# A change to a kernel

A Trainium2 kernel in Tile for eight cores. Each change is traced through the code before it is run; then its result is given, and at the end why.

## The reference

~~~python
import jax, jax.numpy as jnp
from jax import lax
import numpy as np
D_MODEL = 2048
BATCH = 1
SEQ = 256
DEPTH = 1
D_MIX = D_MODEL
D_FOX = D_MIX // 2
D_HGRN = D_MIX - D_FOX
FOX_HEADS = 8
FOX_HEAD_DIM = D_FOX // FOX_HEADS
HGRN_EXPAND = 128
HGRN_HEADS = D_HGRN // HGRN_EXPAND
HGRN_DV = D_HGRN // HGRN_HEADS
D_FF = 5632
CONV_WIDTH = 3
PLE_DIM = 256
Q_BLOCK = 128
CHUNK = 64
EPS = 1e-6
OFF_FOX_K = D_FOX
OFF_FOX_V = 2 * D_FOX
OFF_FOX_F = 3 * D_FOX
OFF_HG_Q = OFF_FOX_F + FOX_HEADS
OFF_HG_F = OFF_HG_Q + D_HGRN
OFF_HG_I = OFF_HG_F + D_HGRN
OFF_HG_G = OFF_HG_I + D_HGRN
N_IN = OFF_HG_G + D_HGRN
kernel_name = 'fox_hgrn2_parallel_hybrid_block'
def rms_norm(x, g):
    xf = x.astype(jnp.float32)
    y = xf * lax.rsqrt(jnp.mean(xf * xf, axis=-1, keepdims=True) + EPS)
    return (y * g.astype(jnp.float32)).astype(x.dtype)
def forgetting_attention(q, k, v, f_logit):
    b, s, h, dh = q.shape
    scale = dh ** -0.5
    c = jnp.cumsum(jax.nn.log_sigmoid(f_logit.astype(jnp.float32)), axis=1).transpose(0, 2, 1)
    qh = q.transpose(0, 2, 1, 3)
    kh = k.transpose(0, 2, 1, 3)
    vh = v.transpose(0, 2, 1, 3)
    outs = []
    for blk in range(s // Q_BLOCK):
        q0 = blk * Q_BLOCK
        q1 = q0 + Q_BLOCK
        logits = jnp.einsum('bhqd,bhkd->bhqk', qh[:, :, q0:q1], kh[:, :, :q1]).astype(jnp.float32) * scale
        logits = logits + c[:, :, q0:q1, None] - c[:, :, None, :q1]
        causal = (q0 + jnp.arange(Q_BLOCK))[:, None] >= jnp.arange(q1)[None, :]
        probs = jax.nn.softmax(jnp.where(causal, logits, -jnp.inf), axis=-1)
        outs.append(jnp.einsum('bhqk,bhkd->bhqd', probs.astype(v.dtype), vh[:, :, :q1]))
    o = jnp.concatenate(outs, axis=2)
    return o.transpose(0, 2, 1, 3).reshape(b, s, h * dh)
def hgrn2_recurrence(q, k, v, log_f):
    b, s, h, dk = q.shape
    dv = v.shape[-1]
    n = s // CHUNK
    def to_chunks(t):
        return t.astype(jnp.float32).reshape(b, n, CHUNK, h, t.shape[-1]).transpose(1, 0, 3, 2, 4)
    tri = jnp.arange(CHUNK)[:, None] >= jnp.arange(CHUNK)[None, :]
    def step(state, xs):
        qc, kc, vc, gc = xs
        cum = jnp.cumsum(gc, axis=2)
        o_inter = jnp.einsum('bhtk,bhkv->bhtv', qc * jnp.exp(cum), state)
        rel = jnp.where(tri[:, :, None], cum[:, :, :, None, :] - cum[:, :, None, :, :], -jnp.inf)
        scores = jnp.einsum('bhtk,bhsk,bhtsk->bhts', qc, kc, jnp.exp(rel))
        o_intra = jnp.einsum('bhts,bhsv->bhtv', scores, vc)
        last = cum[:, :, -1:, :]
        new_state = jnp.exp(last[:, :, 0, :])[..., None] * state + jnp.einsum('bhsk,bhsv->bhkv', kc * jnp.exp(last - cum), vc)
        return new_state, o_inter + o_intra
    state0 = jnp.zeros((b, h, dk, dv), jnp.float32)
    _, o = lax.scan(step, state0, (to_chunks(q), to_chunks(k), to_chunks(v), to_chunks(log_f)))
    return o.transpose(1, 0, 3, 2, 4).reshape(b, s, h, dv).astype(q.dtype)
def hgrn_lower_bounds(w_lb):
    cum = jnp.cumsum(jax.nn.softmax(w_lb.astype(jnp.float32), axis=0), axis=0)
    return cum - cum[0:1]
def token_mixer(h, w_in, b_f, lb, g_o, w_out):
    b, s, _ = h.shape
    z = h @ w_in
    fox_shape = (b, s, FOX_HEADS, FOX_HEAD_DIM)
    q_a = z[..., :OFF_FOX_K].reshape(fox_shape)
    k_a = z[..., OFF_FOX_K:OFF_FOX_V].reshape(fox_shape)
    v_a = z[..., OFF_FOX_V:OFF_FOX_F].reshape(fox_shape)
    f_a = z[..., OFF_FOX_F:OFF_HG_Q] + b_f
    y_fox = forgetting_attention(q_a, k_a, v_a, f_a)
    hg_shape = (b, s, HGRN_HEADS, HGRN_EXPAND)
    hv_shape = (b, s, HGRN_HEADS, HGRN_DV)
    q_b = z[..., OFF_HG_Q:OFF_HG_F]
    f_b = z[..., OFF_HG_F:OFF_HG_I].astype(jnp.float32)
    i_b = z[..., OFF_HG_I:OFF_HG_G]
    g_b = z[..., OFF_HG_G:]
    log_f = jnp.logaddexp(jnp.log(lb), jnp.log1p(-lb) + jax.nn.log_sigmoid(f_b))
    k_b = (1.0 - lb) * jax.nn.sigmoid(-f_b)
    o_b = hgrn2_recurrence(q_b.reshape(hg_shape), k_b.reshape(hg_shape), i_b.reshape(hv_shape), log_f.reshape(hg_shape))
    o_b = rms_norm(o_b, g_o) * jax.nn.silu(g_b.reshape(hv_shape))
    y = jnp.concatenate([y_fox, o_b.reshape(b, s, D_HGRN)], axis=-1)
    return y @ w_out
def conv_ffn(h, w_up, conv_w, conv_b, w_down):
    s = h.shape[1]
    u = h @ w_up
    u_pad = jnp.pad(u, ((0, 0), (CONV_WIDTH - 1, 0), (0, 0)))
    u = sum(conv_w[j] * u_pad[:, j:j + s] for j in range(CONV_WIDTH)) + conv_b
    gate, up = jnp.split(u, 2, axis=-1)
    return (jax.nn.silu(gate) * up) @ w_down
def setup_float32(seed: int = 0) -> dict:
    key = jax.random.key(0)
    ks = jax.random.split(key, 20)
    f32 = jnp.float32
    def nrm(k, shape, fan_in):
        return jax.random.normal(k, shape, f32) * fan_in ** -0.5
    def gain(k, shape):
        return 1.0 + 0.01 * jax.random.normal(k, shape, f32)
    return {
        'x': jax.random.normal(ks[0], (BATCH, SEQ, D_MODEL), f32),
        'p': jax.random.normal(ks[1], (DEPTH, BATCH, SEQ, PLE_DIM), f32),
        'g_mix_pre': gain(ks[2], (DEPTH, D_MODEL)),
        'w_in': nrm(ks[3], (DEPTH, D_MODEL, N_IN), D_MODEL),
        'b_fox_f': jax.random.uniform(ks[4], (DEPTH, FOX_HEADS), f32, minval=1.0, maxval=4.0),
        'w_hgrn_lb': 0.1 * jax.random.normal(ks[5], (DEPTH, D_HGRN), f32),
        'g_hgrn_out': gain(ks[6], (DEPTH, HGRN_DV)),
        'w_out': nrm(ks[7], (DEPTH, D_MIX, D_MODEL), D_MIX),
        'g_mix_post': gain(ks[8], (DEPTH, D_MODEL)),
        'g_ffn_pre': gain(ks[9], (DEPTH, D_MODEL)),
        'w_up': nrm(ks[10], (DEPTH, D_MODEL, 2 * D_FF), D_MODEL),
        'conv_w': nrm(ks[11], (DEPTH, CONV_WIDTH, 2 * D_FF), CONV_WIDTH),
        'conv_b': 0.01 * jax.random.normal(ks[12], (DEPTH, 2 * D_FF), f32),
        'w_down': nrm(ks[13], (DEPTH, D_FF, D_MODEL), D_FF),
        'g_ffn_post': gain(ks[14], (DEPTH, D_MODEL)),
        'g_ple_in': gain(ks[15], (DEPTH, D_MODEL)),
        'w_ple_gate': nrm(ks[16], (DEPTH, D_MODEL, D_MODEL), D_MODEL),
        'w_ple_proj': nrm(ks[17], (DEPTH, PLE_DIM, D_MODEL), PLE_DIM),
        'g_ple_post': gain(ks[18], (DEPTH, D_MODEL)),
    }
def reference_float32(x, p, g_mix_pre, w_in, b_fox_f, w_hgrn_lb, g_hgrn_out, w_out, g_mix_post,
              g_ffn_pre, w_up, conv_w, conv_b, w_down, g_ffn_post,
              g_ple_in, w_ple_gate, w_ple_proj, g_ple_post):
    lbs = hgrn_lower_bounds(w_hgrn_lb)
    h = x
    for i in range(DEPTH):
        mix = token_mixer(rms_norm(h, g_mix_pre[i]), w_in[i], b_fox_f[i], lbs[i], g_hgrn_out[i], w_out[i])
        h = h + rms_norm(mix, g_mix_post[i])
        ff = conv_ffn(rms_norm(h, g_ffn_pre[i]), w_up[i], conv_w[i], conv_b[i], w_down[i])
        h = h + rms_norm(ff, g_ffn_post[i])
        e = p[i] @ w_ple_proj[i]
        gate = jax.nn.sigmoid(rms_norm(h, g_ple_in[i]) @ w_ple_gate[i])
        h = h + rms_norm(e * gate, g_ple_post[i])
    return h
_drawn_inputs = setup_float32
def setup_float32(seed=0):
    import zlib
    import numpy as np
    out = dict(_drawn_inputs(seed))
    spreads = {}
    factors = {'g_mix_pre': 3.495,
     'g_hgrn_out': 34.377,
     'g_mix_post': 35.768,
     'g_ffn_pre': 40.4,
     'conv_b': 41.867,
     'g_ffn_post': 184.293,
     'g_ple_in': 175.018,
     'g_ple_post': 200.0}
    for name, (base, spread) in spreads.items():
        noise = np.random.default_rng([zlib.crc32(name.encode()), seed]).standard_normal(out[name].shape)
        drawn = base * np.exp(spread * noise) if base else spread * noise
        out[name] = __import__('jax').numpy.asarray(drawn.astype(out[name].dtype))
    for name, factor in factors.items():
        out[name] = (out[name] * factor).astype(out[name].dtype)
    return out
def setup_inputs():
    return {k: jnp.asarray(v).astype(jnp.bfloat16) for k, v in setup_float32(0).items()}
def reference(**inputs):
    out = reference_float32(**{k: v.astype(jnp.float32) for k, v in inputs.items()})
    return jax.tree.map(lambda v: v.astype(jnp.bfloat16), out)
~~~

## The kernel

This version passes the check below. Parts that the changes do not touch are left out, as marked.

~~~python
import numpy as np
import concourse.bass as bass
from concourse import mybir
from concourse.libnrt import PhysicalAddress, get_dma_mask_from_physical, logical_to_physical_core_id
ACTF = mybir.ActivationFunctionType
ALU = mybir.AluOpType
AX = mybir.AxisListType
BF = mybir.dt.bfloat16
HF = mybir.dt.float16
F32 = mybir.dt.float32
EPS = 1e-6
D = 2048
G8 = [list(range(8))]
HS = (64, 32, 16, 8, 4, 2, 1)
def input_shard_spec():
    a = ("core_a", "core_b", "hbm")
    c = ("hbm", "core_a", "core_b")
    return {
        "x": (None, None, "hbm"),
        "w_in": (None, "hbm", None),
        "g_mix_pre": (None, "hbm"),
        "w_out": (None, None, c),
# ... lines 23 to 31 left out
def _constants():
# ... lines 33 to 43 left out
        cols.append(same & (s32 % (2 * h) < h) & (t32 % (2 * h) >= h))
    cols.append(s32 == t32)
    cols.append(np.where(s < t, -1e30, 0.0))
    return np.concatenate(cols, axis=1).astype(mybir.dt.np(BF))
def kernel(tc, ins, outs):
    nc = tc.nc
    pid = nc.sync.partition_id()
    E = mybir.EngineType
    with (
        tc.sbuf_pool(name="sb", bufs=1) as sb,
        tc.sbuf_pool(name="wk", bufs=2) as wk,
        tc.psum_pool(name="ps", bufs=1) as pp,
        tc.manual_schedule(engines={E.PE, E.Activation, E.DVE, E.Pool, E.SP}),
    ):
        _body(tc, nc, ins, outs, pid, sb, wk, pp)
def _body(tc, nc, ins, outs, pid, sb, wk, pp):
    act, vec, pool, pe, sp = nc.scalar, nc.vector, nc.gpsimd, nc.tensor, nc.sync
    share = {"fs00": "Yh0", "fs01": "Yf0", "fs10": "Yh1", "fs11": "Yf1", "fr00": "w_k", "fr01": "w_hg",
             "fr10": "w_v", "fr11": "x", "HP0": "w_hf", "HP1": "w_hq", "ZG0": "EK", "ZG1": "EQ", "HB0": "w_q", "HB1": "w_if", "HG": "EB",  "w_mx": "hT",
             "w_g": "w_o", "aT0": "prod", "uc0": "cst", "cb0": "snd0", "cb1": "snd1", "cb2": "snd2",
             "mg_m0": "r_hf", "mg_m1": "r_hq", "h_m0": "gg", "h_m1": "ge", "mg_f0": "r_k", "mg_f1": "r_hg",
             "h_f0": "r_v", "h_f1": "r_if", "t_z0": "gs", "t_z1": "ro", "u_z0": "r_q", "u_z1": "rB", "z0": "zt", "z1": "ab",
             "t_q": "t_hq", "t_k": "t_hq", "t_hg": "t_hq"}
    def S(name, shape, dt=BF):
        return sb.tile(shape, dt, name=name, tag=share.get(name, name))
    def W(name, shape, dt=BF):
        return wk.tile(shape, dt, name=name)
    def P(bank, name, shape, dt=F32):
        return pp.tile(shape, dt, name=name, tag=f"b{bank}")
    def mm(out, lhsT, rhs, start, stop):
        return pe.matmul(out, lhsT, rhs, start=start, stop=stop, skip_group_check=True)
    def after(inst, other):
        tc.add_manual_dep(inst.ins, other.ins.name,
                          mybir.DependencyInfo(mybir.DependencyClass.Sync, mybir.DependencyReason.DATA),
                          reason="placed by hand")
    slot_of = [(j % 4) * 2 + j // 4 for j in range(8)]
    epst = S("epst", [128, 1], F32)
    vec.memset(epst[:], EPS)
    def rsqrt(out, ssum, n):
        act.activation(out, ssum, ACTF.Ln, scale=1.0 / n, bias=epst[:])
        act.activation(out, out, ACTF.Exp, scale=-0.5)
    pair = pid // 2
    x = S("x", [128, 2, 1024])
    xsrc = ins["x"][0].rearrange("(a p) f -> p a f", p=128)
# ... lines 88 to 90 left out
    gv = S("gv", [13, 128])
    sp.dma_start(out=gv[0:8, :], in_=ins["g_mix_pre"][0].rearrange("(k f) -> k f", f=128))
    const = nc.inline_tensor(_constants(), name="mix_consts")
    cst = S("cst", list(const.shape))
    c_seg = cst[:, 0:1024]
    c_pre = cst[:, 1024:1152]
    c_msk = cst[:, 1152:1344]
    c_cau = cst[:, 1344:1472]
    win = ins["w_in"][0].rearrange("(kt p) n -> p kt n", p=128)
    def load_in(name, off, gate=None, n=256):
        t = S(name, [128, 8, n])
        d = sp.dma_start(out=t[:, :, 0:256], in_=win[:, :, bass.ds(pair * 256 + off, 256)])
        if gate is not None:
            after(d, gate)
        return t
    w_hf = load_in("w_hf", 4104)
    w_hq = load_in("w_hq", 3080)
    mine = {e: e.partition_id() % 2 for e in (act, vec)}
    other = {e: (e.partition_id() + 1) % 2 for e in (act, vec)}
# ... lines 110 to 122 left out
    def warm(bank, n):
        pw = P(bank, "pwarm", [128, 256])
        for _ in range(n):
            mm(pw[:], c_one, onec[:], True, True)
    AT = S("AT", [128, 2, 128], HF)
# ... lines 128 to 131 left out
    H = [S(f"H{b}", [128, 8, 256], HF) for b in range(2)]
    fs = [[S(f"fs{b}{p}", [128, 8, 128]) for p in range(2)] for b in range(2)]
    def gather(cc, sem, dst, src):
        inc = cc.remote_dma_broadcast_einops(dst, src, remote_sem=sem, repeat="R p f -> S p R f")
        cc.wait_inc(sem, inc, acquire=[dst])
    names = ("ss", "hf", "hq", "if", "q", "k", "hg", "v")
    width = {"ss": 2, "if": 258}
    recv = {n: S("r_" + n, [128, width.get(n, 256)], F32) for n in names}
    flat = [t[:] for t in Yh + Yf] + [STm[0][:], STm[1][:], H[0][:], H[1][:]] + [recv[n][:] for n in names]
    with tc.collective(replica_groups=G8, shared_outs=flat, sems=len(flat)) as cc:
        def sendbuf(n):
            w = width.get(n, 256)
            return sb.tile([128, w], F32, name="s_" + n, tag=f"snd{names.index(n) % 3}")
        def swap(n, src):
            sem = cc.sems[8 + names.index(n)]
            for arm in tc.SwitchCoreId([mybir.EngineType.Pool], n=128):
                dst = logical_to_physical_core_id(arm.logical ^ 1, arm.node_id_4, trn_type="TRN2")
                pa = PhysicalAddress.from_phys(dst)
                cc.remote_dma(recv[n][:], src[:], remote_sem=sem, pid=pa.pnc, routing_id=pa.rid,
                              dma_engine_mask=get_dma_mask_from_physical(arm.pa.phys, dst))
            cc.wait_inc(sem, 16, acquire=[recv[n][:]])
        ss = S("ss", [128, 2, 2], F32)
        s0 = S("s0", [128, 2], F32)
        rx = S("rx", [128, 2], F32)
        warm(5, 9)
        pg = P(6, "pg", [128, 8], BF)
        pe.transpose(pg[:], gv[0:8, :], ident[0:8, 0:8])
        gT = S("gT", [128, 8], F32)
        hT_ = S("hT", [128, 8, 256], HF)
        hT = [hT_[:, k, :] for k in range(8)]
        ptx = [P(g, f"ptx{g}", [128, 4, 128], BF) for g in range(4)]
        def evac(g):
            a, k0 = g // 2, 4 * (g % 2)
            o = hT_[:, k0 : k0 + 4, 128 * a : 128 * a + 128]
            if g != 1:
                vec.tensor_tensor(o, ptx[g][:], gT[:, k0 : k0 + 4].unsqueeze(2).to_broadcast([128, 4, 128]), ALU.mult)
            else:
                for k in range(4):
                    act.activation(o[:, k, :], ptx[g][:, k, :], ACTF.Copy, scale=gT[:, k0 + k : k0 + k + 1])
        for a in range(2):
            for kt in range(8):
                pe.transpose(ptx[2 * a + kt // 4][:, kt % 4, :], x[:, a, 128 * kt : 128 * kt + 128], ident[:])
        def square(a):
            ja = S(f"ja{a}", [128, 512])
            jv = S(f"jv{a}", [128, 512])
            act.activation(ja[:], x[:, a, 0:512], ACTF.Square, accum_out=ss[:, a, 0:1])
            return vec.scalar_tensor_tensor(jv[:], x[:, a, 512:1024], 1.0, x[:, a, 512:1024], ALU.mult, ALU.mult,
                                            accum_out=ss[:, a, 1:2])
        sq = square(0)
        vec.tensor_copy(gT[:], pg[:])
# ... lines 182 to 186 left out
        sso = sendbuf("ss")
        vec.tensor_tensor(sso[:], ss[:, :, 0], ss[:, :, 1], ALU.add)
        swap("ss", sso)
        w_if = load_in("w_if", 5128, sq, 258)
        def tokmajor(bank, name, w, hook=None):
            ps = P(bank, name, [128, 2, 256])
            for b in range(2):
                if b and hook:
                    hook()
                for kt in range(8):
                    m = mm(ps[:, b, :], hT[kt][:, 128 * b : 128 * b + 128], w[:, kt, 0:256], b == 0 and kt == 0, kt == 7)
            return ps, m
        def featmajor(bank, name, w):
            ps = P(bank, name, [128, 2, 256])
            for h in range(2):
                for kt in range(8):
                    m = mm(ps[:, h, :], w[:, kt, 128 * h : 128 * h + 128], hT[kt], h == 0 and kt == 0, kt == 7)
            return ps, m
        def tok(ps, e, which, b=None):
            c = bass.ds(which[e] * 128, 128)
            return ps[:, :, c] if b is None else ps[:, b, c]
        def send_feat(n, ps):
            o = sendbuf(n)
            act.copy(o[:].unsqueeze(1), ps[:, bass.ds(other[act], 1), :])
            swap(n, o)
        def sum_feat(n, ps):
            t = S(f"t_{n}", [128, 256], F32)
            vec.tensor_tensor(t[:].unsqueeze(1), ps[:, bass.ds(mine[vec], 1), :], recv[n][:].unsqueeze(1), ALU.add)
            return t
# ... lines 216 to 228 left out
        w_q = load_in("w_q", 0, m_hf)
# ... lines 230 to 262 left out
        w_k = load_in("w_k", 1024, m_if)
# ... lines 264 to 277 left out
        EB = S("EB", [128, 2, 8, 128], HF)
# ... lines 279 to 293 left out
        w_v = load_in("w_v", 2048, m_q)
        send_feat("q", ps_q)
        EK = S("EK", [128, 2, 8, 128], HF)
        EQ = S("EQ", [128, 2, 8, 128], HF)
        def products(e, b, c, which=(0, 1)):
            for dst, src, skip in [((EK, kT, 1), (EQ, qT, 0))[i] for i in which]:
                l0 = 1 if c == 0 and b == skip else 4 * c
                l1 = 4 * c + 4
                e.tensor_tensor(dst[:, b, l0:l1, :], EB[:, b, l0:l1, :],
                                src[:, b, :].unsqueeze(1).to_broadcast([128, l1 - l0, 128]), ALU.mult)
# ... lines 304 to 321 left out
        w_o = S("w_o", [128, 16, 256])
        osrc = ins["w_out"][0].rearrange("(kt p) n -> p kt n", p=128)
        def load_o(gate, q):
            d = sp.dma_start(out=w_o[:, 8 * q : 8 * q + 8, :], in_=osrc[:, 8 * q : 8 * q + 8, :])
            after(d, gate)
# ... lines 327 to 361 left out
        prod = S("prod", [128, 2, 192], F32)
# ... lines 363 to 388 left out
        def hook():
            mm(pS[:, 0:128], fq[:, 0:128], fk[:, 0:128], False, True)
            mm(pS[:, 128:384], fq[:, 128:256], fk[:], False, True)
            mm(pO[:, 0, :], iv[:, 0, :], AT[:, 0, :], True, True)
            mm(pO[:, 1, :], iv[:, 0, :], A01[:], False, False)
            mm(pO[:, 1, :], iv[:, 1, :], AT[:, 1, :], False, True)
            pe.transpose(pg2[:], gv[:], ident[0:13, 0:13])
# ... lines 396 to 401 left out
        def softexp(b):
            act.activation(Pr[:, rng[b]], pS[:, rng[b]], ACTF.Exp, bias=nmx[:, b : b + 1], accum_out=sm[:, b : b + 1])
# ... lines 404 to 424 left out
        PT = S("PT", [128, 3, 128], HF)
# ... lines 426 to 445 left out
        warm(3, 14)
        def load(gate, out, in_):
            d = sp.dma_start(out=out, in_=in_)
            after(d, gate)
        w_u = S("w_u", [128, 16, 2, 704])
        usrc = ins["w_up"][0].rearrange("(kt p) n -> p kt n", p=128)
        def load_u(gate, q0, q1):
            for q in range(q0, q1):
                k = 2 * (q // 2)
                load(gate, w_u[:, k : k + 2, q % 2, :], usrc[:, k : k + 2, bass.ds(pid * 704 + 5632 * (q % 2), 704)])
# ... lines 456 to 464 left out
        for half in range(2):
            cols = bass.ds(pid * 704 + 5632 * half, 704)
            load(y_done, cwr[3 * half : 3 * half + 3, :], ins["conv_w"][0][:, cols])
            load(y_done, cwr[6 + half : 7 + half, :], ins["conv_b"][0:1, cols])
        pt = S("pt", [128, 2, 256])
        load(y_done, pt[:], ins["p"][0, 0].rearrange("(a p) f -> p a f", p=128))
        w_pr = S("w_pr", [128, 2, 256])
        load(y_done, w_pr[:], ins["w_ple_proj"][0].rearrange("(k p) n -> p k n", p=128))
        load_u(y_done, 5, 6)
        def stats(b, name, src, gpost, res):
            st = S(f"st_{name}{b}", [128, 3], F32)
            mg = S(f"mg_{name}{b}", [128, 256], F32)
            j1, j2, j3 = (W(f"j{i}", [128, 256]) for i in range(3))
            vec.tensor_tensor(mg[:], src, gpost, ALU.mult)
            act.activation(j1[:], src, ACTF.Square, accum_out=st[:, 0:1])
            vec.scalar_tensor_tensor(j2[:], mg[:], 2.0, res, ALU.mult, ALU.mult, accum_out=st[:, 1:2])
            m = act.activation(j3[:], mg[:], ACTF.Square, accum_out=st[:, 2:3])
            return st, mg, m
        def post_rstd(b, name, ST):
            rd = S(f"rd_{name}{b}", [128, 3], F32)
            r = S(f"r_{name}{b}", [128, 2], F32)
            vec.tensor_reduce(rd[:], ST[:].rearrange("p r f -> p f r"), AX.X, ALU.add)
            rsqrt(r[:, 0:1], rd[:, 0:1], D)
            return rd, r
        def pre_rstd(b, name, rd, r, ssq):
            q = S(f"q_{name}{b}", [128, 1], F32)
            vec.scalar_tensor_tensor(q[:], rd[:, 2:3], r[:, 0:1], rd[:, 1:2], ALU.mult, ALU.add)
            vec.scalar_tensor_tensor(q[:], q[:], r[:, 0:1], ssq, ALU.mult, ALU.add)
            rsqrt(r[:, 1:2], q[:], D)
            return q
        def residual(b, name, mg, r, res, dt=F32):
            h = S(f"h_{name}{b}", [128, 256], dt)
            vec.scalar_tensor_tensor(h[:], mg[:], r[:, 0:1], res, ALU.mult, ALU.add)
            return h
        def featurize(b, name, t, gpre, bank, dt, idn):
            pT = P(bank, f"pT_{name}{b}", [128, 2, 128], dt)
            o = S(f"o_{name}{b}", [128, 2, 128], dt)
            for m in range(2):
                pe.transpose(pT[:, m, :], t[:, 128 * m : 128 * m + 128], idn[:])
            d = vec.tensor_tensor(o[:], pT[:], gpre.unsqueeze(2).to_broadcast([128, 2, 128]), ALU.mult)
            return o, d, pT
        def project(b):
            pM = P(5 + b, f"pM{b}", [128, 256])
            gates = []
            for half, Y in ((1, Yh[b]), (0, Yf[b])):
                for k in range(8):
                    i = mm(pM[:], Y[:, k, :], w_o[:, 8 * half + k, :],
                           half == 1 and k == 0, half == 0 and k == 7)
                gates.append(i)
            st, mg, m = stats(b, "m", pM[:], gp["g_mix_post"][:], xo[:, b, :])
            gather(cc, cc.sems[4 + b], STm[b][:], st[:])
            return mg, m, gates
        def mix_norm(b, mg, rd, r, bank):
            q = pre_rstd(b, "m", rd, r, s0[:, b : b + 1])
            h = residual(b, "m", mg, r, xo[:, b, :])
            hn = S(f"hn{b}", [128, 256], HF)
            vec.tensor_scalar(hn[:], h[:], r[:, 1:2], None, ALU.mult)
            o, d, pT = featurize(b, "m", hn, gT2[:, 0:2], bank, HF, identh)
            gather(cc, cc.sems[6 + b], H[b][:], o[:].rearrange("p m t -> p (m t)"))
            if b == 1:
                vec.tensor_tensor(og[:], pT[:], gT2[:, 2:4].unsqueeze(2).to_broadcast([128, 2, 128]), ALU.mult)
                act.activation(sq1[:], q[:], ACTF.Ln, scale=1.0 / D, bias=epst[:])
                act.activation(sq1[:], sq1[:], ACTF.Exp, scale=0.5)
            return h, q, d
        w_mx = S("w_mx", [128, 16, 128])
        ubank = ((0, 1, 2), (3, 4, 7))
        NS = (4, 4, 3)
        pU = [None, None]
        def up_banks(b):
            pU[b] = [P(ubank[b][i], f"pU{b}{i}", [128, 4, 128]) for i in range(3)]
        def up_mm(b, slot, kt):
            w = w_mx[:, kt, :] if slot == 10 else w_u[:, kt, slot % 2, 128 * (slot // 2) : 128 * (slot // 2) + 128]
            mm(pU[b][slot // 4][:, slot % 4, :], w, H[b][:, slot_of[kt // 2], 128 * (kt % 2) : 128 * (kt % 2) + 128],
               kt == 0 and slot % 4 == 0, kt == 15)
        def up(b, KO, k0=0):
            for kt in range(k0, KO):
                for slot in range(10):
                    up_mm(b, slot, kt)
            for i in range(3):
                for kt in range(KO, 16):
                    for slot in range(4 * i, min(4 * i + 4, 10)):
                        up_mm(b, slot, kt)
            for kt in range(16):
                up_mm(b, 10, kt)
        sq1 = S("sq1", [128, 1], F32)
        og = S("og", [128, 2, 128], HF)
        mg0, m0, g0 = project(0)
        load_u(m0, 6, 9)
        rd0, r0 = post_rstd(0, "m", STm[0])
        mg1, m1, g1 = project(1)
        pcw = P(3, "pcw", [128, 6, 8], BF)
        for j in range(5):
            pe.transpose(pcw[:, j, :], cwr[:, 128 * j : 128 * j + 128], ident[0:8, 0:8])
        pe.transpose(pcw[0:64, 5, :], cwr[:, 640:704], ident[0:8, 0:8])
        pe.transpose(pcw[64:128, 5, :], cwr[:, 640:704], ident[0:8, 0:8])
        ppT = P(4, "ppT", [128, 2, 256], BF)
        for k in range(2):
            for a in range(2):
                pe.transpose(ppT[:, k, 128 * a : 128 * a + 128], pt[:, a, 128 * k : 128 * k + 128], ident[:])
        h1, q1 = [None] * 2, [None] * 2
        warm(1, 10)
        h1[0], q1[0], d0 = mix_norm(0, mg0, rd0, r0, 5)
        load_u(d0, 9, 16)
        pT = S("pT", [128, 2, 256])
# ... lines 569 to 576 left out
        for half in range(2):
            vec.tensor_copy(cwp[:, half, :, 0:3], pcw[:, 0:5, 3 * half : 3 * half + 3])
            vec.tensor_copy(cwp[:, half, :, 3:4], pcw[:, 0:5, 6 + half : 7 + half])
            sl = slice(64 * half, 64 * half + 64)
            vec.tensor_copy(cw[sl, 10, 0:3], pcw[sl, 5, 3 * half : 3 * half + 3])
            vec.tensor_copy(cw[sl, 10, 3:4], pcw[sl, 5, 6 + half : 7 + half])
        warm(1, 8)
        cwh = S("cwh", [128, 11, 1], HF)
        vec.tensor_copy(cwh[:], cw[:, :, 1:2])
        up_banks(0)
        for kt in range(2):
            for slot in range(10):
                up_mm(0, slot, kt)
        h1[1], q1[1], d1 = mix_norm(1, mg1, rd1, r1, 6)
        eh = S("eh", [128, 2, 256], F32)
        act.copy(eh[:], pE[:])
        w_d = S("w_d", [128, 6, D])
        dsrc = ins["w_down"][0]
        for j in range(6):
            n = 64 if j == 5 else 128
            load(d1, w_d[0:n, j, :], dsrc[128 * j : 128 * j + n, :])
        w_g = S("w_g", [128, 16, 256])
        gsrc = ins["w_ple_gate"][0].rearrange("(kt p) n -> p kt n", p=128)
        for q in range(2):
            load(d1, w_g[:, 8 * q : 8 * q + 8, :], gsrc[:, 8 * q : 8 * q + 8, :])
        for n in ("g_ffn_post", "g_ple_post"):
            load(d1, gp[n][:], ins[n][0:1, :].to_broadcast([128, 256]))
        for q in range(8):
            for half in range(2):
                pool.tensor_copy(w_mx[:, 2 * q : 2 * q + 2, 64 * half : 64 * half + 64],
                                 w_u[:, 2 * q : 2 * q + 2, half, 640:704])
    fr = [[S(f"fr{b}{p}", [128, 8, 128]) for p in range(2)] for b in range(2)]
    STf = [S(f"STf{b}", [128, 8, 3], F32) for b in range(2)]
    HP = [S(f"HP{b}", [128, 8, 256]) for b in range(2)]
    STz = [S(f"STz{b}", [128, 8, 1], F32) for b in range(2)]
    ZG = [S(f"ZG{b}", [128, 8, 256]) for b in range(2)]
    HB = [S(f"HB{b}", [128, 8, 256]) for b in range(2)]
    for t in ZG + HB:
        pool.memset(t[:], 0.0)
    HG = S("HG", [128, 8, 256], HF)
    flat = [t[:] for u in (fr[0], fr[1], STf, HP, STz, ZG, HB, [HG]) for t in u]
    with tc.collective(replica_groups=G8, shared_outs=flat, sems=15) as cc:
        hal = S("hal", [128, 11, 2], F32)
        hc = S("hc", [128, 11, 2], F32)
        hm = S("hm", [128, 11], F32)
        aT = [S(f"aT{b}", [128, 6, 128]) for b in range(2)]
        cbs = {}
        def conv_head(b, i, then=None):
            n = NS[i]
            lo = 4 * i
            uc = S(f"uc{(3 * b + i) % 2}", [128, 4, 128], HF)
            cb = S(f"cb{i}", [128, 4, 128], HF)
            c1 = S("c1", [128, 4, 128], HF)
            c0 = S("c0", [128, 4, 128], HF)
            cbs[b, i] = cb
            act.copy(uc[:, 0:n, :], pU[b][i][:, 0:n, :])
            if then:
                then()
            if b == 0:
                pool.tensor_copy(hal[:, lo : lo + n, :], uc[:, 0:n, 126:128])
            for s in range(n):
                w = cw[:, lo + s, :]
                if s % 2 or b == 0:
                    act.activation(cb[:, s, :], uc[:, s, :], ACTF.Identity, scale=w[:, 2:3], bias=w[:, 3:4])
                else:
                    vec.tensor_scalar(cb[:, s, :], uc[:, s, :], w[:, 2:3], w[:, 3:4], ALU.mult, ALU.add)
                if s % 2:
                    act.activation(c0[:, s, :], uc[:, s, :], ACTF.Copy, scale=w[:, 0:1])
                else:
                    vec.tensor_scalar(c0[:, s, :], uc[:, s, :], w[:, 0:1], None, ALU.mult)
            vec.tensor_tensor(c1[:, 0:n, :], uc[:, 0:n, :], cwh[:, lo : lo + n, :].to_broadcast([128, n, 128]), ALU.mult)
            vec.tensor_tensor(cb[:, 0:n, 1:128], cb[:, 0:n, 1:128], c1[:, 0:n, 0:127], ALU.add)
            vec.tensor_tensor(cb[:, 0:n, 2:128], cb[:, 0:n, 2:128], c0[:, 0:n, 0:126], ALU.add)
            if b == 1:
                vec.tensor_tensor(cb[:, 0:n, 0:2], cb[:, 0:n, 0:2], hc[:, lo : lo + n, :], ALU.add)
        def conv_tail(b, i):
            cb = cbs[b, i]
            sg = W("sg", [128, 2, 128], HF)
            act.activation(sg[:], cb[:, 0 : 3 : 2, :], ACTF.Silu)
            if i == 2:
                um = W("um", [64, 128], HF)
                vec.tensor_copy(um[:], cb[64:128, 2, :])
                vec.tensor_tensor(aT[b][:, 4, :], sg[:, 0, :], cb[:, 1, :], ALU.mult)
                vec.tensor_tensor(aT[b][0:64, 5, :], sg[0:64, 1, :], um[:], ALU.mult)
            else:
                vec.tensor_tensor(aT[b][:, 2 * i : 2 * i + 2, :], sg[:], cb[:, 1:4:2, :], ALU.mult)
# ... lines 663 to 672 left out
        pool.tensor_tensor(hm[:], hal[:, :, 0], cw[:, :, 0], ALU.mult)
        pool.tensor_tensor(hc[:, :, 0], hc[:, :, 0], hm[:], ALU.add)
        pool.tensor_tensor(hc[:, :, 1], hal[:, :, 1], cw[:, :, 0], ALU.mult)
        up(1, 0)
        dbank = ((0, 1, 2, 5), (3, 4, 7, 6))
        def down(b, c):
            pd = P(dbank[b][c], f"pd{b}{c}", [128, 8, 64])
            for j in range(6):
                np_ = 64 if j == 5 else 128
                mm(pd[:].rearrange("p r f -> p (r f)"), aT[b][0:np_, j, :],
                   w_d[0:np_, j, :].rearrange("p (r q f) -> p q r f", r=8, q=4)[:, c], j == 0, j == 5)
            return pd
        def evacuate(b, c, pd, e):
            c2 = 64 * (c % 2)
            (act.copy if e is act else vec.tensor_copy)(
                fs[b][c // 2][:, :, c2 : c2 + 64].rearrange("p (k h) f -> p h k f", h=2),
                pd[:].rearrange("p (h k) f -> p h k f", h=2))
            if c % 2:
                p = c // 2
                sem = cc.sems[2 * b + p]
                inc = cc.remote_dma_broadcast_einops(fr[b][p][:], fs[b][p][:], remote_sem=sem,
                                                     rearrange="R P S F -> S P R F")
                cc.wait_inc(sem, inc, acquire=[fr[b][p][:]])
        def reduced(b, pF=None, pieces=(0, 1)):
            pF = pF or P(dbank[b][0], f"pF{b}", [128, 256])
            for p in pieces:
                for r in range(8):
                    mm(pF[:, 128 * p : 128 * p + 128], ident[:], fr[b][p][:, r, :], p == 0 and r == 0, r == 7)
            return pF
        def ff_stats(b, pF):
            st, mg, _ = stats(b, "f", pF[:], gp["g_ffn_post"][:], h1[b][:])
            gather(cc, cc.sems[4 + b], STf[b][:], st[:])
            return mg
        def ple_rows(b, mg):
            rd, r = post_rstd(b, "f", STf[b])
            hb = residual(b, "fb", mg, r, h1[b][:], BF)
            pre_rstd(b, "f", rd, r, q1[b][:])
            return hb, r
        def ple_turn(b, hb):
            pT = P(dbank[b][1], f"pT_f{b}", [128, 2, 128], BF)
            for m in range(2):
                pe.transpose(pT[:, m, :], hb[:, 128 * m : 128 * m + 128], ident[:])
            return pT
        def ple_send(b, pT, mg, r):
            o = S(f"o_f{b}", [128, 2, 128], BF)
            vec.tensor_tensor(o[:], pT[:], gT2[:, 2:4].unsqueeze(2).to_broadcast([128, 2, 128]), ALU.mult)
            gather(cc, cc.sems[6 + b], HP[b][:], o[:].rearrange("p m t -> p (m t)"))
            return residual(b, "f", mg, r, h1[b][:], BF)
        def ple_mm(pG, X, k0=0, k1=16):
            for kt in range(k0, k1):
                mm(pG[:], X[:, slot_of[kt // 2], 128 * (kt % 2) : 128 * (kt % 2) + 128], w_g[:, kt, :], kt == 0, kt == 15)
        eg = S("eg", [128, 2, 256], F32)
        def gated(b, t, e):
            z = S(f"z{b}", [128, 256], F32)
            zg = S(f"zg{b}", [128, 256])
            jz = W("j0", [128, 256])
            st = S(f"st_z{b}", [128, 1], F32)
            vec.tensor_tensor(z[:], t[:], eh[:, b, :], ALU.mult)
            if e is act:
                act.activation(jz[:], z[:], ACTF.Square, accum_out=st[:])
            else:
                vec.scalar_tensor_tensor(jz[:], z[:], 1.0, z[:], ALU.mult, ALU.mult, accum_out=st[:])
            vec.tensor_tensor(zg[:], t[:], eg[:, b, :], ALU.mult)
            to_first(cc.sems[10 + b], ZG[b], zg)
            gather(cc, cc.sems[8 + b], STz[b][:], st[:])
        def to_first(sem, dst, src):
            for arm in tc.SwitchCoreId([mybir.EngineType.Pool], n=128):
                rank = arm.logical % 8
                first = logical_to_physical_core_id(arm.logical - rank, arm.node_id_4, trn_type="TRN2")
                pa = PhysicalAddress.from_phys(first)
                cc.remote_dma(dst[:, (rank % 2) * 4 + rank // 2, :], src[:], remote_sem=sem, pid=pa.pnc, routing_id=pa.rid,
                              dma_engine_mask=get_dma_mask_from_physical(arm.pa.phys, first))
        def at_first(*pairs):
            for arm in tc.SwitchCoreId([mybir.EngineType.Pool], n=128):
                if arm.logical % 8 == 0:
                    peers = [logical_to_physical_core_id(arm.logical + r, arm.node_id_4, trn_type="TRN2") for r in range(8)]
                    n = sum(bin(get_dma_mask_from_physical(p, peers[0])).count("1") for p in peers)
                    for sem, dst in pairs:
                        cc.wait_inc(sem, n, acquire=[dst[:]])
        def final_rstd(b):
            rd = S(f"rd_z{b}", [128, 1], F32)
            r = S(f"r_z{b}", [128, 1], F32)
            vec.tensor_reduce(rd[:], STz[b][:].rearrange("p r f -> p f r"), AX.X, ALU.add)
            rsqrt(r[:], rd[:], D)
            return r
        def finish(b, r):
            zs = [ZG[b][:, 4 * h : 4 * h + 4, :].rearrange("p k f -> p (k f)") for h in range(2)]
            hs = [HB[b][:, 4 * h : 4 * h + 4, :].rearrange("p k f -> p (k f)") for h in range(2)]
            act.activation(zs[1], zs[1], ACTF.Copy, scale=r[:])
            vec.tensor_scalar(zs[0], zs[0], r[:], None, ALU.mult)
            for h in range(2):
                vec.tensor_tensor(zs[h], zs[h], hs[h], ALU.add)
                sp.dma_start(out=outs[0][0][128 * b : 128 * b + 128, 1024 * h : 1024 * h + 1024], in_=zs[h])
        gather(cc, cc.sems[12], HG[:], og[:].rearrange("p m t -> p (m t)"))
        conv_head(1, 0)
        conv_head(1, 1)
        conv_tail(1, 0)
        pdA = [down(0, c) for c in range(4)]
        conv_head(1, 2, lambda: evacuate(0, 0, pdA[0], act))
        conv_tail(1, 1)
        evacuate(0, 1, pdA[1], act)
        conv_tail(1, 2)
        evacuate(0, 2, pdA[2], vec)
        evacuate(0, 3, pdA[3], act)
        act.preload_act_table_set("natural_log_exp_and_others")
        pdB = [down(1, 0)]
        pF0 = reduced(0)
        pdB += [down(1, 1)]
        evacuate(1, 0, pdB[0], act)
        mgA = ff_stats(0, pF0)
        evacuate(1, 1, pdB[1], vec)
        pdB += [down(1, 2)]
        rdA, rA = post_rstd(0, "f", STf[0])
        hbA = residual(0, "fb", mgA, rA, h1[0][:], BF)
        pTA = ple_turn(0, hbA)
        pdB += [down(1, 3)]
        evacuate(1, 2, pdB[2], vec)
        pre_rstd(0, "f", rdA, rA, q1[0][:])
        h2A = ple_send(0, pTA, mgA, rA)
        to_first(cc.sems[13], HB[0], h2A)
        vec.tensor_tensor(eg[:], eh[:], gp["g_ple_post"][:].unsqueeze(1).to_broadcast([128, 2, 256]), ALU.mult)
        evacuate(1, 3, pdB[3], act)
        pF1 = P(dbank[1][0], "pF1", [128, 256])
        reduced(1, pF1, (0,))
        pGA = P(7, "pG0", [128, 256])
        ple_mm(pGA, HP[0], 0, 5)
        reduced(1, pF1, (1,))
        ple_mm(pGA, HP[0], 5, 10)
        mgB = ff_stats(1, pF1)
        pTB = P(4, "pT_f1", [128, 2, 128])
        for m in range(2):
            pe.transpose(pTB[:, m, :], mgB[:, 128 * m : 128 * m + 128], identf[:])
        ple_mm(pGA, HP[0], 10, 16)
        oB = S("o_f1", [128, 2, 128])
        vec.tensor_tensor(oB[:], pTB[:], gT2[:, 2:4].unsqueeze(2).to_broadcast([128, 2, 128]), ALU.mult)
        gather(cc, cc.sems[7], HP[1][:], oB[:].rearrange("p m t -> p (m t)"))
        tA = S("t_z0", [128, 256], F32)
        uA = S("u_z0", [128, 256], F32)
        vec.tensor_scalar(uA[:], pGA[:], rA[:, 1:2], None, ALU.mult)
        act.activation(tA[:], uA[:], ACTF.Abs)
        act.activation(tA[:], tA[:], ACTF.Exp, scale=-1.0)
        rdB = S("rd_f1", [128, 3], F32)
        rB_ = S("r_f1", [128, 2], F32)
        vec.tensor_reduce(rdB[:], STf[1][:].rearrange("p r f -> p f r"), AX.X, ALU.add)
        act.activation(tA[:], tA[:], ACTF.Ln, bias=1.0)
        rsqrt(rB_[:, 0:1], rdB[:, 0:1], D)
        vec.scalar_tensor_tensor(tA[:], uA[:], 0.0, tA[:], ALU.min, ALU.subtract)
        act.activation(tA[:], tA[:], ACTF.Exp)
        pGh = P(5, "pGh", [128, 256])
        ple_mm(pGh, HG)
        pre_rstd(1, "f", rdB, rB_, q1[1][:])
        h2B = residual(1, "f", mgB, rB_, h1[1][:], BF)
        gated(0, tA, vec)
        Gh = S("Gh", [128, 256], F32)
        act.activation(Gh[:], pGh[:], ACTF.Copy, scale=sq1[:])
        to_first(cc.sems[14], HB[1], h2B)
        act.preload_act_table_set("sigmoid_and_others")
        pGB = P(6, "pG1", [128, 256])
        ple_mm(pGB, HP[1])
        tB = S("t_z1", [128, 256], F32)
        vec.scalar_tensor_tensor(tB[:], pGB[:], rB_[:, 0:1], Gh[:], ALU.mult, ALU.add)
        act.activation(tB[:], tB[:], ACTF.Sigmoid, scale=rB_[:, 1:2])
        gated(1, tB, act)
        act.preload_act_table_set("natural_log_exp_and_others")
        at_first((cc.sems[13], HB[0]), (cc.sems[10], ZG[0]), (cc.sems[14], HB[1]), (cc.sems[11], ZG[1]))
        rzA = final_rstd(0)
        finish(0, rzA)
        rzB = final_rstd(1)
        finish(1, rzB)
~~~

## The check

Each version is built for the chip and then run in the instruction-level simulator with its race detector on. The run must end, and the outputs must be finite and agree with the reference within bounds. A version can fail by a data race, a semaphore race, a deadlock, NaN or inf, wrong values, a read of memory that it has not written, or a refusal by the build. The simulator fills memory that was never written with NaN and refuses most reads of bytes that still belong to an earlier tile. Tile gives a tile its slot at its first write; tiles of one tag take their slots in the order in which the code first writes them, while other ready work may be reordered; a deadlock over slots is found when the kernel is built.

## Change 1, to the kernel above

~~~diff
--- before.py
+++ after.py
@@ -59,8 +59,8 @@
 def _body(tc, nc, ins, outs, pid, sb, wk, pp):
     act, vec, pool, pe, sp = nc.scalar, nc.vector, nc.gpsimd, nc.tensor, nc.sync
     share = {"fs00": "Yh0", "fs01": "Yf0", "fs10": "Yh1", "fs11": "Yf1", "fr00": "w_k", "fr01": "w_hg",
-             "fr10": "w_v", "fr11": "x", "HP0": "w_hf", "HP1": "w_hq", "ZG0": "EK", "ZG1": "EQ", "HB0": "w_q", "HB1": "w_if", "HG": "EB",  "w_mx": "hT",
-             "w_g": "w_o", "aT0": "prod", "uc0": "cst", "cb0": "snd0", "cb1": "snd1", "cb2": "snd2",
+             "fr10": "w_v", "fr11": "x", "HP0": "w_hf", "HP1": "w_hq", "O0": "w_k", "O1": "w_v", "w_g0": "EK", "w_g1": "EQ", "Q0": "w_o", "Q10": "w_q", "eg": "w_u", "Q11": "w_if", "HG": "EB",  "w_mx": "hT",
+             "aT0": "prod", "uc0": "cst", "cb0": "snd0", "cb1": "snd1", "cb2": "snd2",
              "mg_m0": "r_hf", "mg_m1": "r_hq", "h_m0": "gg", "h_m1": "ge", "mg_f0": "r_k", "mg_f1": "r_hg",
              "h_f0": "r_v", "h_f1": "r_if", "t_z0": "gs", "t_z1": "ro", "u_z0": "r_q", "u_z1": "rB", "z0": "zt", "z1": "ab",
              "t_q": "t_hq", "t_k": "t_hq", "t_hg": "t_hq"}
@@ -595,10 +595,10 @@
         for j in range(6):
             n = 64 if j == 5 else 128
             load(d1, w_d[0:n, j, :], dsrc[128 * j : 128 * j + n, :])
-        w_g = S("w_g", [128, 16, 256])
+        w_g = [S(f"w_g{q}", [128, 8, 256]) for q in range(2)]
         gsrc = ins["w_ple_gate"][0].rearrange("(kt p) n -> p kt n", p=128)
         for q in range(2):
-            load(d1, w_g[:, 8 * q : 8 * q + 8, :], gsrc[:, 8 * q : 8 * q + 8, :])
+            load(d1, w_g[q][:], gsrc[:, 8 * q : 8 * q + 8, :])
         for n in ("g_ffn_post", "g_ple_post"):
             load(d1, gp[n][:], ins[n][0:1, :].to_broadcast([128, 256]))
         for q in range(8):
@@ -608,19 +608,19 @@
     fr = [[S(f"fr{b}{p}", [128, 8, 128]) for p in range(2)] for b in range(2)]
     STf = [S(f"STf{b}", [128, 8, 3], F32) for b in range(2)]
     HP = [S(f"HP{b}", [128, 8, 256]) for b in range(2)]
-    STz = [S(f"STz{b}", [128, 8, 1], F32) for b in range(2)]
-    ZG = [S(f"ZG{b}", [128, 8, 256]) for b in range(2)]
-    HB = [S(f"HB{b}", [128, 8, 256]) for b in range(2)]
-    for t in ZG + HB:
+    Q0 = S("Q0", [128, 8, 257], F32)
+    Q = [[Q0[:, 0:4, :], Q0[:, 4:8, :]], [S(f"Q1{h}", [128, 4, 257], F32)[:] for h in range(2)]]
+    for t in [Q0] + Q[1]:
         pool.memset(t[:], 0.0)
     HG = S("HG", [128, 8, 256], HF)
-    flat = [t[:] for u in (fr[0], fr[1], STf, HP, STz, ZG, HB, [HG]) for t in u]
-    with tc.collective(replica_groups=G8, shared_outs=flat, sems=15) as cc:
+    flat = [t[:] for u in (fr[0], fr[1], STf, HP, [Q0] + Q[1], [HG]) for t in u]
+    with tc.collective(replica_groups=G8, shared_outs=flat, sems=11) as cc:
         hal = S("hal", [128, 11, 2], F32)
         hc = S("hc", [128, 11, 2], F32)
         hm = S("hm", [128, 11], F32)
         aT = [S(f"aT{b}", [128, 6, 128]) for b in range(2)]
         cbs = {}
+        pk = [S(f"pk{b}", [128, 257], F32) for b in range(2)]
         def conv_head(b, i, then=None):
             n = NS[i]
             lo = 4 * i
@@ -713,34 +713,34 @@
             for m in range(2):
                 pe.transpose(pT[:, m, :], hb[:, 128 * m : 128 * m + 128], ident[:])
             return pT
+        def residual2(b, mg, r):
+            vec.scalar_tensor_tensor(pk[b][:, 128:256].bitcast(BF), mg[:], r[:, 0:1], h1[b][:], ALU.mult, ALU.add)
         def ple_send(b, pT, mg, r):
             o = S(f"o_f{b}", [128, 2, 128], BF)
             vec.tensor_tensor(o[:], pT[:], gT2[:, 2:4].unsqueeze(2).to_broadcast([128, 2, 128]), ALU.mult)
             gather(cc, cc.sems[6 + b], HP[b][:], o[:].rearrange("p m t -> p (m t)"))
-            return residual(b, "f", mg, r, h1[b][:], BF)
+            residual2(b, mg, r)
         def ple_mm(pG, X, k0=0, k1=16):
             for kt in range(k0, k1):
-                mm(pG[:], X[:, slot_of[kt // 2], 128 * (kt % 2) : 128 * (kt % 2) + 128], w_g[:, kt, :], kt == 0, kt == 15)
+                mm(pG[:], X[:, slot_of[kt // 2], 128 * (kt % 2) : 128 * (kt % 2) + 128], w_g[kt // 8][:, kt % 8, :], kt == 0, kt == 15)
         eg = S("eg", [128, 2, 256], F32)
         def gated(b, t, e):
             z = S(f"z{b}", [128, 256], F32)
-            zg = S(f"zg{b}", [128, 256])
             jz = W("j0", [128, 256])
-            st = S(f"st_z{b}", [128, 1], F32)
+            st = pk[b][:, 256:257]
             vec.tensor_tensor(z[:], t[:], eh[:, b, :], ALU.mult)
             if e is act:
-                act.activation(jz[:], z[:], ACTF.Square, accum_out=st[:])
+                act.activation(jz[:], z[:], ACTF.Square, accum_out=st)
             else:
-                vec.scalar_tensor_tensor(jz[:], z[:], 1.0, z[:], ALU.mult, ALU.mult, accum_out=st[:])
-            vec.tensor_tensor(zg[:], t[:], eg[:, b, :], ALU.mult)
-            to_first(cc.sems[10 + b], ZG[b], zg)
-            gather(cc, cc.sems[8 + b], STz[b][:], st[:])
+                vec.scalar_tensor_tensor(jz[:], z[:], 1.0, z[:], ALU.mult, ALU.mult, accum_out=st)
+            vec.tensor_tensor(pk[b][:, 0:128].bitcast(BF), t[:], eg[:, b, :], ALU.mult)
+            to_first(cc.sems[8 + b], Q[b], pk[b])
         def to_first(sem, dst, src):
             for arm in tc.SwitchCoreId([mybir.EngineType.Pool], n=128):
                 rank = arm.logical % 8
                 first = logical_to_physical_core_id(arm.logical - rank, arm.node_id_4, trn_type="TRN2")
                 pa = PhysicalAddress.from_phys(first)
-                cc.remote_dma(dst[:, (rank % 2) * 4 + rank // 2, :], src[:], remote_sem=sem, pid=pa.pnc, routing_id=pa.rid,
+                cc.remote_dma(dst[rank % 2][:, rank // 2, :], src[:], remote_sem=sem, pid=pa.pnc, routing_id=pa.rid,
                               dma_engine_mask=get_dma_mask_from_physical(arm.pa.phys, first))
         def at_first(*pairs):
             for arm in tc.SwitchCoreId([mybir.EngineType.Pool], n=128):
@@ -748,22 +748,24 @@
                     peers = [logical_to_physical_core_id(arm.logical + r, arm.node_id_4, trn_type="TRN2") for r in range(8)]
                     n = sum(bin(get_dma_mask_from_physical(p, peers[0])).count("1") for p in peers)
                     for sem, dst in pairs:
-                        cc.wait_inc(sem, n, acquire=[dst[:]])
-        def final_rstd(b):
-            rd = S(f"rd_z{b}", [128, 1], F32)
+                        cc.wait_inc(sem, n, acquire=dst)
+        def finish(b):
+            at_first((cc.sems[8 + b], Q[b]))
+            rd = S(f"rd_z{b}", [128, 2], F32)
             r = S(f"r_z{b}", [128, 1], F32)
-            vec.tensor_reduce(rd[:], STz[b][:].rearrange("p r f -> p f r"), AX.X, ALU.add)
-            rsqrt(r[:], rd[:], D)
-            return r
-        def finish(b, r):
-            zs = [ZG[b][:, 4 * h : 4 * h + 4, :].rearrange("p k f -> p (k f)") for h in range(2)]
-            hs = [HB[b][:, 4 * h : 4 * h + 4, :].rearrange("p k f -> p (k f)") for h in range(2)]
-            act.activation(zs[1], zs[1], ACTF.Copy, scale=r[:])
-            vec.tensor_scalar(zs[0], zs[0], r[:], None, ALU.mult)
             for h in range(2):
-                vec.tensor_tensor(zs[h], zs[h], hs[h], ALU.add)
-                sp.dma_start(out=outs[0][0][128 * b : 128 * b + 128, 1024 * h : 1024 * h + 1024], in_=zs[h])
-        gather(cc, cc.sems[12], HG[:], og[:].rearrange("p m t -> p (m t)"))
+                vec.tensor_reduce(rd[:, h : h + 1], Q[b][h][:, :, 256:257].rearrange("p r f -> p f r"), AX.X, ALU.add)
+            vec.tensor_tensor(rd[:, 0:1], rd[:, 0:1], rd[:, 1:2], ALU.add)
+            rsqrt(r[:], rd[:, 0:1], D)
+            o = S(f"O{b}", [128, 8, 256])
+            act.activation(o[:, 4:8, :], Q[b][1][:, :, 0:128].bitcast(BF), ACTF.Copy, scale=r[:])
+            vec.tensor_scalar(o[:, 0:4, :], Q[b][0][:, :, 0:128].bitcast(BF), r[:], None, ALU.mult)
+            for h in range(2):
+                sl = slice(4 * h, 4 * h + 4)
+                vec.tensor_tensor(o[:, sl, :], o[:, sl, :], Q[b][h][:, :, 128:256].bitcast(BF), ALU.add)
+                sp.dma_start(out=outs[0][0][128 * b : 128 * b + 128, 1024 * h : 1024 * h + 1024],
+                             in_=o[:, sl, :].rearrange("p k f -> p (k f)"))
+        gather(cc, cc.sems[10], HG[:], og[:].rearrange("p m t -> p (m t)"))
         conv_head(1, 0)
         conv_head(1, 1)
         conv_tail(1, 0)
@@ -788,8 +790,7 @@
         pdB += [down(1, 3)]
         evacuate(1, 2, pdB[2], vec)
         pre_rstd(0, "f", rdA, rA, q1[0][:])
-        h2A = ple_send(0, pTA, mgA, rA)
-        to_first(cc.sems[13], HB[0], h2A)
+        ple_send(0, pTA, mgA, rA)
         vec.tensor_tensor(eg[:], eh[:], gp["g_ple_post"][:].unsqueeze(1).to_broadcast([128, 2, 256]), ALU.mult)
         evacuate(1, 3, pdB[3], act)
         pF1 = P(dbank[1][0], "pF1", [128, 256])
@@ -821,11 +822,10 @@
         pGh = P(5, "pGh", [128, 256])
         ple_mm(pGh, HG)
         pre_rstd(1, "f", rdB, rB_, q1[1][:])
-        h2B = residual(1, "f", mgB, rB_, h1[1][:], BF)
+        residual2(1, mgB, rB_)
         gated(0, tA, vec)
         Gh = S("Gh", [128, 256], F32)
         act.activation(Gh[:], pGh[:], ACTF.Copy, scale=sq1[:])
-        to_first(cc.sems[14], HB[1], h2B)
         act.preload_act_table_set("sigmoid_and_others")
         pGB = P(6, "pG1", [128, 256])
         ple_mm(pGB, HP[1])
@@ -834,8 +834,5 @@
         act.activation(tB[:], tB[:], ACTF.Sigmoid, scale=rB_[:, 1:2])
         gated(1, tB, act)
         act.preload_act_table_set("natural_log_exp_and_others")
-        at_first((cc.sems[13], HB[0]), (cc.sems[10], ZG[0]), (cc.sems[14], HB[1]), (cc.sems[11], ZG[1]))
-        rzA = final_rstd(0)
-        finish(0, rzA)
-        rzB = final_rstd(1)
-        finish(1, rzB)
+        finish(0)
+        finish(1)
~~~

### Trace

1. Hunks in order.
 - `share`: ZG, HB and the whole `w_g` go; `O0`→`w_k`, `O1`→`w_v`, `w_g0`→`EK`, `w_g1`→`EQ`, `Q0`→`w_o`, `Q10`→`w_q`, `Q11`→`w_if`, `eg`→`w_u` are added.
 - Gate weights: one [128,16,256] tile becomes two [128,8,256] tiles.
 - Receive buffers: STz, ZG, HB become `Q0` [128,8,257] F32 and `Q10`, `Q11` [128,4,257] F32; sems go from 15 to 11; `pk0`, `pk1` [128,257] F32 are new.
 - `residual2`, `ple_send`, `ple_mm`, `gated`, `to_first`: h2, gated product and sum of squares go into one packet, sent on sem 8+b.
 - `at_first`/`finish`: one wait per b, statistics from column 256, result in `O{b}`. HG moves to sem 10.
 - Call sites: HB sends, `h2A`, `h2B` and `final_rstd` go.

2. Sizes. `w_o` is 16·256·2 = 8192 B and `Q0` is 8·257·4 = 8224 B, so that tag grows by 32 B. `w_q` is 4096 B and `Q10` is 4112 B, so 16 B more. `w_if` is 8·258·2 = 4128 B and holds `Q11` at 4112 B. `EK` and `EQ` are 2·8·128·2 = 4096 B, equal to `w_g0` and `w_g1`. `O0` is 4096 B, as is `w_k`. `eg` at 2048 B fits in the 45056 B of `w_u`. New tags: two `pk` of 1028 B. Gone: `eg`'s own 2048 B, two `zg` of 512 B, two `st_z` and STz. The total falls even with some padding.

3. Does `Q0`'s memset wait on something behind it? `w_o` is read by `mm(pM[:], Y[:, k, :], w_o[...])` in `project(0)` and `project(1)`, both traced before the memset. Pool's preceding work is the `w_mx` copies, which need `w_u` loads only. `w_q` and `w_if` serve the first projections; some readers are in left-out lines, but their sends (`send_feat("q", ps_q)`) precede `project`. No edge runs from those to the memset backwards.

4. `w_g0` in `EK`: the load carries `after(d, gate)` with gate `d1`, the multiply in `mix_norm(1)`. `EK` is written in `products` and consumed by the mixer's matmuls, some left out. The mixer output feeds `Yh`/`Yf`, which `project(1)` reads before `d1`. A release of `EK` therefore needs nothing that comes after the load on SP.

5. `eg` in `w_u`. Readers of `w_u` are `up_mm` for slots 0 to 9 on PE and the Pool copies into `w_mx`. The last are in `up(1, 0)`, traced before `conv_head(1, 0)`. The write of `eg` on VectorE comes after the convolutions, whose `act.copy(uc..., pU[b][i]...)` already needs those matmuls. Does any `up` matmul wait for VectorE work later than `eg`? Its operands are H, `w_u`, `w_mx` and banks 3, 4, 7, all settled earlier. No cycle.

6. `O0` in `w_k`: the tag's order is `w_k`, `fr00`, `O0`. `fr00` is a shared output of the collective still open; may its slot be reused inside it? All remote writes to it are counted by `cc.wait_inc(sem, inc, acquire=[fr[b][p][:]])`, and its readers are the PE matmuls in `reduced(0)`. `mg_m0` on `r_hf` is the same kind of reuse inside the first collective, so the builder has the means for it. The reuse is ordered: `O0`'s first write comes after pF0, whose statistics feed the whole chain to `finish(0)`. For `O1`, `fr10` is read in `reduced(1, pF1, (0,))`, also upstream. Every core writes only its own O; a peer's writes to `fr00` have all landed by then.

7. Packet contents. `pk[0][:, 128:256].bitcast(BF)` is 128 words, 256 bf16, and matches `mg[:]` and `h1` at [128,256]. Columns 0:128 get `t*eg` in `gated`. Column 256 gets `accum_out=st`. Is every word written before sending, for both b? For b=0, `ple_send` calls `residual2(0)`, traced before `gated(0, tA, vec)`. For b=1, `residual2(1, mgB, rB_)` precedes `gated(1, tB, act)`. So 128+128+1 = 257 words, all written, by VectorE and, for st of b=1, ScalarE; the send reads the entire tile and is in `gated` after all of them, so the dependencies cover it. Nothing writes `pk` again.

8. Could packing two bf16 into an F32 word create a NaN pattern that a checker sees? The upper half of the word is itself a bf16 with the same exponent field, so a finite bf16 gives a finite F32. Source and destination are both F32, so the DMA is a copy and no cast.

9. Operands. Byte offsets 0, 512 and 1024 within a 1028 B row are element-aligned; the Trainium skill's SBUF page requires a multiple of the element size. A row of Q is 257 words, so block k starts at 1028·k bytes, even and a multiple of 4. As bf16, `Q[b][1][:, :, 0:128]` has step 514, count 4, then 256 contiguous elements. Partitions come from dim 0 only. All inputs start at partition 0, so the quadrant hang does not apply.

10. `to_first`: rank 0 writes `dst[0][:, 0, :]`, rank 3 writes `dst[1][:, 1, :]`, rank 7 writes `dst[1][:, 3, :]`. The old index `(rank % 2) * 4 + rank // 2` gave 0, 5 and 7, the same places. `Q[0]` is two views of `Q0`, and `Q[1]` is two tile views; indexing `dst[h][:, k, :]` yields [128,257] in either case, matching `src[:]`.

11. Semaphores: 0-3 fr, 4-5 STf, 6-7 HP, 8-9 packets, 10 HG; eleven in all. On core 0 sem 8 gets one DMA per peer, eight in total, and `n` sums the mask bits of eight peers. Sem 9 likewise. Could a sem-9 increment satisfy the wait on 8? The indices differ. Nobody waits on 11 to 14 any more.

12. Deadlock through two `at_first` blocks: on Pool, the wait for sem 8 precedes that for sem 9, but both `gated` sends are already issued on Pool on every core. Core 0's own `gated(1)` precedes too. Neither wait depends on `finish`.

13. Memset versus remote writes into core 0: `Q0`, `Q10` and `Q11` are in `flat`, given as `shared_outs`, and the memsets are traced before the collective opens. All bytes, 257 columns included, are zeroed. On ranks 1 to 7 no packet arrives, so sums are 0, Ln sees EPS, and the outputs are finite zeros, as before.

14. `finish(b)`: each `vec.tensor_reduce` adds four values of column 256 into `rd[:, h]`, then both halves are added, covering all eight cores. This replaces the STz gather, which only core 0's result needed. `r` scales h=1 on ScalarE and h=0 on VectorE into `o`, then h2 is added and each half stored to columns 1024·h. Roundings stay bf16 at the same places: product, scaled product, h2, sum.

15. `ple_mm`: kt=0 reads `w_g[0][:, 0, :]`, kt=7 `w_g[0][:, 7, :]`, kt=8 `w_g[1][:, 0, :]`, kt=15 `w_g[1][:, 7, :]`; loads take `gsrc[:, 8q:8q+8]`, so rows match. No surviving printed line names ZG, HB, STz, `h2A` or `final_rstd`.

16. Weighing: no fault was found. The riskiest access is the reuse of `fr00` as `O0` in the open collective, closed by the counted wait on fr and by `reduced` upstream of `finish`. Next is the bitcast packet, closed by the three writers in step 7. Remaining doubt lies in builder treatment of the bitcast views and of the 1028 B remote rows, on which no printed line speaks. The forecast is that the version will pass.

Verdict before the run: it passes the check (chance of passing: 83 in 100).

### Result

The version passed the check.

## Why change 1 passed

A near version produced NaN or inf:

~~~text
concourse.bass_interp.WorkerFailure: Worker process crashed during simulation: 2 (exit code 1), 5 (exit code 1), 6 (exit code 1), 8 (exit code 1)
Worker 2 raised bass_rust.NonfiniteError: pk0_1949 has 1 nan elements, 0.0015199416342412452%
(The other workers' errors are in this exception's `raised`, and on stderr.)
~~~

From that version to this one (the hunks that bear on the fault; 2 others are left out):

~~~diff
--- before.py
+++ after.py
@@ -621,5 +621,5 @@
         aT = [S(f"aT{b}", [128, 6, 128]) for b in range(2)]
         cbs = {}
-        pk = [S(f"pk{b}", [128, 514]) for b in range(2)]
+        pk = [S(f"pk{b}", [128, 257], F32) for b in range(2)]
         def conv_head(b, i, then=None):
             n = NS[i]
@@ -715,5 +715,5 @@
             return pT
         def residual2(b, mg, r):
-            vec.scalar_tensor_tensor(pk[b][:, 256:512], mg[:], r[:, 0:1], h1[b][:], ALU.mult, ALU.add)
+            vec.scalar_tensor_tensor(pk[b][:, 128:256].bitcast(BF), mg[:], r[:, 0:1], h1[b][:], ALU.mult, ALU.add)
         def ple_send(b, pT, mg, r):
             o = S(f"o_f{b}", [128, 2, 128], BF)
@@ -728,5 +728,5 @@
             z = S(f"z{b}", [128, 256], F32)
             jz = W("j0", [128, 256])
-            st = pk[b][:, 512:514].bitcast(F32)
+            st = pk[b][:, 256:257]
             vec.tensor_tensor(z[:], t[:], eh[:, b, :], ALU.mult)
             if e is act:
@@ -734,5 +734,5 @@
             else:
                 vec.scalar_tensor_tensor(jz[:], z[:], 1.0, z[:], ALU.mult, ALU.mult, accum_out=st)
-            vec.tensor_tensor(pk[b][:, 0:256], t[:], eg[:, b, :], ALU.mult)
+            vec.tensor_tensor(pk[b][:, 0:128].bitcast(BF), t[:], eg[:, b, :], ALU.mult)
             to_first(cc.sems[8 + b], Q[b], pk[b])
         def to_first(sem, dst, src):
~~~

The easiest place to break is the type under which the packet's bytes are declared. Each `pk` row mixes 512 bf16 values with one F32 sum of squares. The near version declared `pk` as bf16 with 514 columns and wrote the sum through `pk[b][:, 512:514].bitcast(F32)`.

Seen as bf16, the sum's low 16 bits are arbitrary mantissa bits. If the bits at the bf16 exponent's place are all ones and the bits below are not all zero, they read as a NaN, although the F32 is finite. The message fits: 1 NaN in 128·514 = 65792 elements is 0.00152 %. It names `pk0_1949` but not the element. The other 512 columns are written with the same bytes in the version that passed with finite outputs, which leaves the low half of the sum.

`pk = [S(f"pk{b}", [128, 257], F32) for b in range(2)]` keeps it right. The sum `pk[b][:, 256:257]` is read as the F32 it is. The bf16 parts are written through `bitcast(BF)`; each F32 word takes its sign and exponent from a whole bf16, so finite bf16 values give a finite F32.

The rule is that the finiteness test runs on most operands that an instruction or a DMA reads, in the dtype of the view through which it is read; the send reads `src[:]` with no bitcast, so here that is the dtype under which `pk` is declared. The near version's raw bytes were sound, and a same-dtype copy would carry them unchanged; a chip run of it was not run.

The trace in hindsight. The forecast was right. Step 8 decided it: a pair of finite bf16 values makes a finite F32 word. It did not name the opposite packing, which fails.

Step 3 is false in "need `w_u` loads only": `w_mx` shares tag `hT`, so its first write also needs `hT` released; those readers are early.

Step 6 is true on core 0 only in "whose statistics feed the whole chain to `finish(0)`": on the other cores `Q` holds zeros and no packet arrives, so there `O0` is ordered after `reduced(0)` by the release of the slot of `fr00`.

Step 12 is false in "on Pool, the wait for sem 8 precedes that for sem 9": `cc.wait_inc` executes nothing by default and later accesses to `Q[b]` wait.

The pass settles, in the simulator, step 16's doubt about bitcast views and 1028 B rows, and the reuse of `fr00`. Steps 3 and 4 rested partly on left-out lines.

To carry over. When a change packs values of different dtypes into one tile, check what each element reads as in the dtype of every view through which it is read, which is the tile's declared dtype where the read takes no bitcast: bf16 pairs inside F32 stay finite, but an F32 split into bf16 halves can show a NaN.
